# A change to a kernel

A Trainium2 kernel in raw Bass. Each change is traced through the code before it is run; then its result is given, and at the end why.

## The inputs

From the reference program:

~~~python
D_MODEL = 1024
BATCH = 1
SEQ = 1024
DEPTH = 2
HEAD_DIM = 64
A_HEADS = 4
A_QK = 2 * HEAD_DIM
A_V = 2 * HEAD_DIM
A_WIDTH = A_HEADS * A_V
B_HEADS = 8
B_DIM = HEAD_DIM
B_WIDTH = B_HEADS * B_DIM
DILATED_BRANCHES = ((128, 1), (512, 4), (2048, 16))
ATTN_BLOCK = 128
EVEN_IN = 2 * A_HEADS * A_QK + A_WIDTH + 3 * B_WIDTH
C_HEADS = 4
C_DK = D_MODEL // 2 // C_HEADS
C_DV = D_MODEL // C_HEADS
C_GATE_RANK = 16
C_TAU = 16.0
C_CHUNK = 64
ODD_IN = 2 * C_HEADS * C_DK + 2 * C_HEADS * C_DV + C_GATE_RANK
FFN_HIDDEN = -(-8 * D_MODEL // (3 * 256)) * 256
N_EVEN = (DEPTH + 1) // 2
N_ODD = DEPTH // 2
EPS = 1e-6
kernel_name = "hybrid_diffattn_dilated_gla_block"
f32 = jnp.float32
_drawn_inputs = setup_inputs
def setup_inputs(seed: int = 0) -> dict:
    key = jax.random.key(seed)
    ks = jax.random.split(key, 20)
    def w(k, shape, fan_in, gain=1.0):
        return jax.random.normal(k, shape, f32) * (gain * fan_in ** -0.5)
    return {
        "x": jax.random.normal(ks[0], (BATCH, SEQ, D_MODEL), f32),
        "c": jax.random.normal(ks[1], (BATCH, D_MODEL), f32),
        "ada_w": w(ks[2], (DEPTH, D_MODEL, 6 * D_MODEL), D_MODEL, 0.5),
        "ada_b": 0.01 * jax.random.normal(ks[3], (DEPTH, 6 * D_MODEL), f32),
        "norm_g": 1.0 + 0.02 * jax.random.normal(ks[4], (DEPTH, 4, D_MODEL), f32),
        "ev_w_in": w(ks[5], (N_EVEN, D_MODEL, EVEN_IN), D_MODEL),
        "ev_lambda": 0.1 * jax.random.normal(ks[6], (N_EVEN, 4, HEAD_DIM), f32),
        "ev_subln_g": 1.0 + 0.02 * jax.random.normal(ks[7], (N_EVEN, A_V), f32),
        "ev_w_out": w(ks[8], (N_EVEN, A_WIDTH + B_WIDTH, D_MODEL), A_WIDTH + B_WIDTH),
        "od_w_in": w(ks[9], (N_ODD, D_MODEL, ODD_IN), D_MODEL),
        "od_w_g2": w(ks[10], (N_ODD, C_GATE_RANK, C_HEADS * C_DK), C_GATE_RANK),
        "od_b_g2": 0.1 * jax.random.normal(ks[11], (N_ODD, C_HEADS * C_DK), f32),
        "od_head_g": 1.0 + 0.02 * jax.random.normal(ks[12], (N_ODD, C_DV), f32),
        "od_w_out": w(ks[13], (N_ODD, C_HEADS * C_DV, D_MODEL), C_HEADS * C_DV),
        "ffn_w_gate": w(ks[14], (DEPTH, D_MODEL, FFN_HIDDEN), D_MODEL),
        "ffn_w_up": w(ks[15], (DEPTH, D_MODEL, FFN_HIDDEN), D_MODEL),
        "ffn_w_down": w(ks[16], (DEPTH, FFN_HIDDEN, D_MODEL), FFN_HIDDEN),
    }
def setup_inputs(seed=0):
    import zlib
    import numpy as np
    out = dict(_drawn_inputs(seed))
    spreads = {}
    factors = {}
    for name, (base, spread) in spreads.items():
        noise = np.random.default_rng([zlib.crc32(name.encode()), seed]).standard_normal(out[name].shape)
        drawn = base * np.exp(spread * noise) if base else spread * noise
        out[name] = __import__('jax').numpy.asarray(drawn.astype(out[name].dtype))
    for name, factor in factors.items():
        out[name] = (out[name] * factor).astype(out[name].dtype)
    return out
~~~

## The kernel

This version passes the check below. Parts that the changes do not touch are left out, as marked.

~~~python
from contextlib import ExitStack
import math
import numpy as np
import concourse.bass as bass
from concourse import mybir
D = 1024
S = 1024
P = 128
KB = D // P
HALF = S // 2
A_HEADS, B_HEADS, HEAD_DIM = 4, 8, 64
C_HEADS, C_DK, C_DV, C_RANK, C_TAU = 4, 128, 256, 16, 16.0
FFN = 2816
FB = FFN // P
NIN = [24, 25]
EPS = 1e-6
SCORE_SCALE = HEAD_DIM ** -0.5
# ... lines 18 to 25 left out
USE_IN, USE_OUT, USE_FFN = [0, 0], [0, 0], [0, 0]
USE_OUT[0] = NIN[0]
USE_FFN[0] = USE_OUT[0] + 2 * KB
USE_IN[1] = USE_FFN[0] + 2 * FFN_UNITS
USE_OUT[1] = USE_IN[1] + 2 * NIN[1]
# ... lines 31 to 36 left out
def trunk_kernel(nc, xT, cT, weights, ada_w, ada_bT, norm_gT, lam_p, subln_g, w_g2, b_g2, head_g,
# ... lines 38 to 41 left out
    with ctx:
        def sb(name, shape, dt=f32):
            return ctx.enter_context(nc.sbuf_tensor(name, shape, dt))
        def sem(name):
            return ctx.enter_context(nc.semaphore(name))
# ... lines 47 to 54 left out
        h_hi = sb("h_hi", [P, KB, HALF], f32r)
        h_lo = sb("h_lo", [P, KB, HALF], f32r)
        w_raw = sb("w_raw", [P, 2, 1024])
        w_hi = sb("w_hi", [P, 2, 1024], f32r)
        w_lo = sb("w_lo", [P, 2, 1024], f32r)
# ... lines 60 to 69 left out
        ones = sb("ones", [P, P])
# ... lines 71 to 74 left out
        ada_b = sb("ada_b", [P, 96])
        mod = sb("mod", [P, 96])
# ... lines 77 to 79 left out
        ps = ctx.enter_context(nc.psum_tensor("ps", [P, 4096], f32))
        def bank(b, n=512):
            return ps[:, b * 512:b * 512 + n]
# ... lines 83 to 97 left out
        hh, hl = [h_hi, h1_hi], [h_lo, h1_lo]
# ... lines 99 to 105 left out
        bias = arena[:, 14336:16384].rearrange("p (c k) -> p c k", c=2)
# ... lines 107 to 110 left out
        acc_one = rinv[:, 0:2, :].rearrange("p c t -> p (c t)")
# ... lines 112 to 114 left out
        pr = [pr_flat[:, t:t + 2048].rearrange("p (c k) -> p c k", c=2) for t in (0, 2048)]
# ... lines 116 to 130 left out
        mx, nmx, rs = small[:, 0:16], small[:, 16:32], small[:, 32:48]
# ... lines 132 to 143 left out
        hi_done, lo_done = sem("w_hi_done"), sem("w_lo_done")
        unit_used = sem("unit_used")
# ... lines 146 to 153 left out
        ada_used, acc_done, ada_mm, mod_done = sem("ada_used"), sem("ada_summed"), sem("ada_mm"), sem("mod_done")
# ... lines 155 to 158 left out
        ch_done, qk_hi, qk_lo, v_out = sem("chunk_done"), sem("qk_high"), sem("qk_low"), sem("v_copied")
        y_hi, y_stored, y_full = sem("y_high"), sem("y_stored"), sem("y_loaded")
        s_done = [sem("scores0"), sem("scores1")]
        s_read = [sem("scores_read0"), sem("scores_read1")]
        nm_done, exp_done, w_done = sem("neg_max"), sem("exp_done"), sem("weights_done")
        ta_done, ta_free = sem("turned_a"), sem("turned_a_read")
        td_done, td_free = sem("turned_d"), sem("turned_d_read")
        pv_done, o_done = sem("pv_done"), sem("o_read")
# ... lines 167 to 174 left out
        waited = sem("wait_carried")
# ... lines 176 to 204 left out
        LANE = [8, 14]
# ... lines 206 to 215 left out
        def lane_count(kind, n, lane):
            return 1 + sum(g[1] == lane for m in range(n) for g in lanes(kind, m))
        def events(b, t):
            return LANE[0] * min(b, 4) + LANE[1] * max(b - 4, 0) + t
        def chunk_of(c):
            if c < 6:
                return ((0, 0), (1, 0), (0, 1), (1, 1), (2, 0), (2, 1))[c]
            return c // 2, c % 2
        def last_chunk(u):
            return (2, 3, 5)[u] if u < 3 else 2 * u + 1
        def chunk_bank(c):
# ... lines 227 to 232 stand in the diff
        def _(sp):
            sp.sem_inc(st_done, 16)
            sp.dma_start(cs[:, :], cT).then_inc(s_const, 16)
            sp.dma_start(ada_b[:, :], ada_bT).then_inc(s_const, 16)
# ... lines 237 to 254 left out
            def unit(pack, use, s):
                sp.wait_ge(lo_done, use + 1)
                src = weights[pack] if isinstance(pack, int) else weights[bass.ds(pack, 1)].rearrange("u p n -> (u p) n")
                sp.dma_start(w_raw[:, s, :], src).then_inc(raw_full[s], 16)
# ... lines 259 to 262 left out
            def project(half):
                use, n_ada = in_base(1, half), [12, 4][half]
# ... lines 265 to 293 left out
            def attention():
                raw(0)
                raw(1)
                sp.wait_ge(mod_done, 1)
# ... lines 298 to 336 left out
            def gated():
                sp.wait_ge(st_done, 16 * 2 * PAIRS_IN + 16)
                sp.wait_ge(hl_done, 8 * (h_job(1, 0, 1) + 1))
                sp.wait_ge(mod_done, 9)
# ... lines 341 to 352 left out
            for layer in range(2):
# ... lines 354 to 363 left out
                for half in range(2):
                    use = ffn_base(layer, half)
# ... lines 366 to 374 left out
        def _(pool):
            pool.sem_inc(lo_done, 2)
            def lo(use, s):
                pool.wait_ge(hi_done, use + 1)
                pool.tensor_tensor(w_lo[:, s, :], w_raw[:, s, :], w_hi[:, s, :].bitcast(f32),
                                   ALU.subtract).then_inc(lo_done, 1)
# ... lines 381 to 389 left out
            with pool.Fori(0, USE_OUT[1] // 2) as i:
# ... lines 391 to 395 left out
            with pool.Fori(USE_OUT[1] // 2, (USE_FFN[1] + 2 * FFN_UNITS) // 2) as i:
                for s in range(2):
                    lo(2 * i + s, s)
        @block.tensor
# ... lines 400 to 406 stand in the diff
                    if job is not None:
                        pe.wait_ge(hl_done, KB * job + k + 1)
                    if y_new and k == 0:
                        pe.wait_ge(y_full, 64)
                    if y_new and k == HEADS - 1:
# ... lines 412 to 430 stand in the diff
                        if down_before is not None:
                            pe.wait_ge((dn_ev0, dn_ev1)[s], 4 * down_before + j + 1)
                        pe.wait_ge((free0, free1)[s], tiles + 2 * i + j)
                        unit(use + 4 * i + 2 * j + s, (use + s) % 2, 2 * j + s, job if j == s == 0 else None)
            def pairs(layer, phase, half, use, tiles, n, job):
                post, pre = hosted(layer, phase, half)
                if phase == "out":
                    for i in range(PAIRS_OUT):
                        for s in range(2):
                            pe.wait_ge((free0, free1)[s], tiles + i)
                            if layer == 0:
                                unit(use + 2 * i + s, (use + s) % 2, 2 * (i % 2) + s, None, hh[half], hl[half],
                                     y_new=half == i == s == 0)
                            else:
                                unit(use + 2 * i + s, (use + s) % 2, 2 * (i % 2) + s, job if i == s == 0 else None)
# ... lines 446 to 450 left out
                two_pairs(use, tiles, 0, job, {("in", 1, 0): 1, ("ffn", 0, 1): 0, ("ffn", 1, 1): 2}.get((phase, layer, half)))
# ... lines 452 to 454 left out
                if pre:
                    two_pairs(use, tiles, 1, None)
# ... lines 457 to 461 left out
            def mean(layer, kind, half):
                n = stat_job(layer, kind, half)
                if n < 2:
                    pe.wait_ge(sq_done, n + 1)
                    for k in range(KB):
                        mm = pe.matmul(bank((7, 5)[n]), mean_w[:, :], (y3, sq1)[n][:, k, :], start=k == 0, stop=k == KB - 1)
                    mm.then_inc(mean_done, 1)
# ... lines 469 to 473 left out
            def ada_turn(n, groups, acc=ada_acc):
                pe.wait_ge(acc_done, n + 1)
                if n:
                    pe.wait_ge(mod_done, n)
                for g in range(groups):
                    for m in range(KB):
                        mm = pe.matmul(bank(6)[:, g * 8 + m:g * 8 + m + 1], acc[:, g, m * P:(m + 1) * P],
                                       ones[:, 0:1], start=True, stop=True)
                mm.then_inc(ada_mm, 1)
            def turn_v(b, group):
                pe.wait_ge(v_out, 2 * b + 2)
                for lane in range(2):
                    pe.wait_ge((ta_free, td_free)[lane], group)
                    for n in range(4):
                        m = 4 * lane + n
                        mm = pe.transpose(bank(4 + lane)[:, n * P:(n + 1) * P], v_sb[:, m * P:(m + 1) * P], ident[:, :])
                    mm.then_inc((ta_done, td_done)[lane], 1)
            def scores(n, b, slot):
                pe.wait_ge(s_read[0], 8 * b + n + 1)
                pe.wait_ge(s_read[1], 8 * b + n + 1)
                if n == 0:
                    pe.wait_ge(qk_lo, 4 * b + 4)
                W = 256 * ((n + 2) // 2)
                for k0 in range(0, W, 512):
                    w = min(512, W - k0)
                    for term, (q, k) in enumerate(((q_high, k_high), (q_low, k_high), (q_high, k_low))):
                        for c in range(2):
                            rows = slice(64 * c, 64 * c + 64)
                            mm = pe.matmul(ps[:, c * 1024 + k0:c * 1024 + k0 + w],
                                           q[slot][rows, n * P:(n + 1) * P], k[slot][rows, k0:k0 + w],
                                           start=term == 0, stop=term == 2)
                            if term == 2 and k0 + w == W:
                                mm.then_inc(s_done[c], 1)
            def attention_block(kind, b, slot, last=False):
                before = lambda t: events(b, t)
                def turn_weights(n, part=0):
                    count = [lane_count(kind, n, lane) + part for lane in range(2)]
                    if kind == 0:
                        pe.wait_ge(w_done, 8 * b + n + 1 + 1)
                    for c, lane, k0, m in lanes(kind, n):
                        if kind == 1 and k0 != 4 * part:
                            continue
                        if kind == 1:
                            pe.wait_ge(exp_done, 16 * b + 2 * n + c + 1 + 1)
                        pe.wait_ge((ta_free, td_free)[lane], before(count[lane]) + 1)
                        for i in range(m):
                            mm = pe.transpose(bank(4 + lane)[:, i * P:(i + 1) * P],
                                              pr[n % 2][:, c, (k0 + i) * P:(k0 + i + 1) * P], ident[:, :])
                        mm.then_inc((ta_done, td_done)[lane], 1)
                        count[lane] += 1
                def weigh(n):
# ... lines 525 to 532 stand in the diff
                                           v_tok[:, kb, :], start=kb == 0, stop=kb == n)
                    mm.then_inc(pv_done, 1)
                def turn_out():
                    if kind == 0:
                        pe.wait_ge(o_ready, b + 1)
# ... lines 538 to 579 stand in the diff
                pe.wait_ge(free0, T_OUT[1] + 1)
                pe.wait_ge(free1, T_OUT[1] + 1)
                pe.wait_ge(glr_done, 2)
                pe.wait_ge(mod_done, 9)
                with pe.Fori(0, C_HEADS) as h:
                    pe.wait_ge(g_w, 32 * h + 32)
                    pe.wait_ge(g_yt, 4 * h + 1)
                    for n in range(2):
                        mm = pe.matmul(bank(n), wg2[:, :], glr[:, n * 512:(n + 1) * 512], start=True, stop=True)
                    mm.then_inc(g_z, 1)
# ... lines 590 to 592 left out
                    for n in range(4):
                        for i in range(2):
                            for b in range(2):
                                m = 2 * n + i
                                mm = pe.transpose(bank(4 + n)[:, i * 256 + b * P:i * 256 + (b + 1) * P],
                                                  gvr[:, b, m * P:(m + 1) * P], ident[:, :])
                        mm.then_inc(g_vt, 1)
                    pe.wait_ge(g_zread, 2 * h + 2)
                    for j in range(LEVELS + 1):
                        pe.wait_ge(g_x, 8 * h + j + 1)
                        pe.wait_ge(g_pred, 16 * h + 2 * max(0, j - 1) + 1)
                        for n in range(8):
                            t = slice(n * P, (n + 1) * P)
                            a, b = (gx[:, (j - 1) % 2, t], gx[:, (j - 1) % 2, t]) if j else (gk[:, t], gq[:, t])
                            mm = pe.matmul(bank(2 * (j % 2) + n // 4)[:, (n % 4) * P:(n % 4 + 1) * P], a, b,
                                           start=True, stop=True)
                        mm.then_inc(g_s, 1)
                        if j == 1:
                            pe.wait_ge(g_qk_done, 2 * h + 2)
                            for n in range(2):
                                pe.wait_ge(g_vtr, 4 * h + 4)
                                for i in range(4):
                                    m = 4 * n + i
                                    mm = pe.transpose(bank(4 + n)[:, i * P:(i + 1) * P], ke[:, m * P:(m + 1) * P], ident[:, :])
                                mm.then_inc(g_kt, 1)
                    pe.wait_ge(g_pred, 16 * h + 16 + 1)
                    pe.wait_ge(g_ktr, 2 * h + 2)
                    for n in range(8):
# ... lines 621 to 628 left out
                        mm = pe.matmul(bank(4 + n % 2)[:, 0:C_DV], attnT[:, n, :], gv_tok[:, n, :], start=True, stop=n == 0)
                        if n:
                            pe.wait_ge(g_st, 8 * h + n + 1)
                            mm = pe.matmul(bank(4 + n % 2)[:, 0:C_DV], qe[:, t], state, start=False, stop=True)
                        mm.then_inc(g_o, 1)
                    for b in range(2):
                        for n in range(2):
                            pe.wait_ge(g_on, 2 * h + n + 1)
                            for i in range(4):
                                mm = pe.transpose(bank(2 * b + n)[:, i * P:(i + 1) * P],
                                                  go[:, 4 * n + i, b * P:(b + 1) * P], ident[:, :])
                            mm.then_inc(g_ot, 1)
                pe.wait_ge(g_yt, 4 * C_HEADS + 1)
            def down(layer, half):
                use, d = ffn_base(layer, half) + 2 * FB, dn_idx(layer, half)
# ... lines 644 to 647 left out
                def row(i, s, first, last):
                    u = use + 2 * i + s
                    slot = (use + s) % 2
# ... lines 651 to 659 left out
                    for m in range(KB):
                        mm = pe.matmul(bank(m), w_lo[:, slot, cols[m]], a_hi[:, s, :], start=False, stop=last)
# ... lines 662 to 674 left out
            for layer in range(2):
                if layer == 0:
                    attention()
                else:
                    for half in range(2):
                        use = in_base(1, half)
# ... lines 681 to 696 left out
        def _(a):
            for count in (free0, exp_done, ta_free, o_done, g_or):
                a.sem_inc(count, 1)
            def hi_at(base, i, s):
                slot = (base + s) % 2
                a.wait_ge(raw_full[slot], 16 * ((base + s) // 2 + i) + 16)
                a.wait_ge(unit_used, base + 2 * i + s + 1)
                a.activation(w_hi[:, slot, :], w_raw[:, slot, :], ACT.Copy).then_inc(hi_done, 1)
            def hi_u(u):
                a.wait_ge(raw_full[u % 2], 16 * (u // 2) + 16)
                if u > 1:
                    a.wait_ge(ch_done, last_chunk(u - 2) + 1)
                a.activation(w_hi[:, u % 2, :], w_raw[:, u % 2, :], ACT.Copy).then_inc(hi_done, 1)
            def evict(c):
                u, half = chunk_of(c)
                b, j = divmod(u, 3)
                t = slice(half * HALF, (half + 1) * HALF)
                a.wait_ge(ch_done, c + 1)
                if j < 2:
                    a.activation((q_high, k_high)[j][b % 2][:, t], bank(chunk_bank(c)), ACT.Copy).then_inc(qk_hi, 1)
                else:
                    a.activation(v_sb[:, t], bank(chunk_bank(c)), ACT.Copy).then_inc(v_out, 1)
# ... lines 719 to 737 left out
            def root(layer, kind, half):
                a.wait_ge(mean_done, stat_job(layer, kind, half) + 1)
                a.activation(rinv[:, rinv_slot(kind, half), :], bank(5 if stat_job(layer, kind, half) == 1 else 7), ACT.Sqrt, bias=eps_c).then_inc(root_done, 1)
            def write_h(k, src, first_unit, norm=None):
                if k == 0:
                    a.wait_ge(unit_used, first_unit + 2)
                if norm:
# ... lines 745 to 748 left out
                    a.activation(dst[:, k, :], y3[:, k, :], ACT.Identity, bias=mod[:, sh:sh + 1]).then_inc(hh_done, 1)
                else:
                    a.activation(h_hi[:, k, :], src, ACT.Copy).then_inc(hh_done, 1)
# ... lines 752 to 768 left out
            def project(half):
# ... lines 770 to 772 left out
                def pair(i, j):
                    for s in range(2):
                        if half or i:
                            hi_at(base, i, s)
                    a.wait_ge(unit_used, base + 2 * i + 3)
# ... lines 778 to 788 left out
                hi_at(base + 24, 0, 0)
                a.wait_ge(glr_mm, half + 1)
                a.activation(glr[:, half * HALF:(half + 1) * HALF], bank(5), ACT.Copy).then_inc(glr_done, 1)
            def attention():
                a.wait_ge(lam_dot, 2)
                def copy_v(b, group):
# ... lines 795 to 800 stand in the diff
                    def copy_a(dst, m):
                        nonlocal count
# ... lines 803 to 814 stand in the diff
                        if kind == 0:
                            r = r0[:, 2 * n:2 * n + 1]
                            out = bank(6, P)
                            a.activation(junk, out, ACT.Square, scale=r, accum_out=ms[:, n:n + 1])
                            a.activation(o_sb[:, n, :], out, ACT.Copy, scale=r).then_inc(o_done, 1)
                        else:
                            a.wait_ge(w_done, 8 * b + n + 1 + 1)
                            for c in range(2):
# ... lines 823 to 869 stand in the diff
                with a.Fori(0, C_HEADS) as h:
                    a.wait_ge(g_z, h + 1)
                    a.activation(gd, ps[:, 0:1024], ACT.Abs, bias=bg2[:, :]).then_inc(g_zread, 1)
                    a.drain()
                    a.activation(gd, gd, ACT.Exp, scale=-1.0)
                    a.drain()
                    a.activation(gd, gd, ACT.Ln, bias=1.0).then_inc(g_sp, 1)
# ... lines 877 to 880 left out
                    for lv in range(LEVELS):
# ... lines 882 to 884 left out
                        a.activation(v[:, :, 0, :], v[:, :, 0, :], ACT.Exp, scale=-1.0 / C_TAU)
                        a.activation(v[:, :, 1, :], v[:, :, 1, :], ACT.Exp, scale=1.0 / C_TAU)
                        a.drain().then_inc(g_f, 1)
                        if lv == 0:
                            a.activation(qe, gb, ACT.Exp, scale=1.0 / C_TAU).then_inc(g_eb, 1)
                            a.activation(eblast, gb.rearrange("p (n t) -> p n t", t=P)[:, :, P - 1], ACT.Exp, scale=1.0 / C_TAU)\
                                .then_inc(g_eb, 1)
                            a.wait_ge(g_ekd, h + 1)
                            a.activation(ke, ke, ACT.Exp, scale=1.0 / C_TAU).then_inc(g_ek, 1)
# ... lines 894 to 906 left out
                    a.activation(ms, ms, ACT.Sqrt, bias=eps_c, scale=1.0 / C_DV).then_inc(g_root, 1)
# ... lines 908 to 911 left out
            a.activation(lam2, lam2, ACT.Exp).then_inc(lam_exp, 1)
# ... lines 913 to 918 left out
            a.wait_ge(mod_done, 1)
# ... lines 920 to 1005 left out
        def _(v):
# ... lines 1007 to 1019 left out
            def xn(layer, kind, half, k):
                g = 8 * (4 * layer + (0 if kind == 0 else 2)) + k
                v.scalar_tensor_tensor(y3[:, k, :], x[:, k, half * HALF:(half + 1) * HALF], gain[:, g:g + 1],
                                       rinv[:, half, :], ALU.mult, ALU.mult).then_inc(xn_done, 1)
            def h_low(layer, kind, half, k, src=None):
                v.wait_ge(hh_done, 8 * h_job(layer, kind, half) + k + 1)
                dst, high = (hl[half], hh[half]) if (layer, kind) == (0, 0) else (h_lo, h_hi)
                if kind == 1:
                    v.tensor_tensor(h_lo[:, k, :], src[:, k, :], h_hi[:, k, :].bitcast(f32), ALU.subtract).then_inc(hl_done, 1)
                else:
                    sh = 48 * layer + (0 if kind == 0 else 24) + k
                    v.scalar_tensor_tensor(dst[:, k, :], y3[:, k, :], mod[:, sh:sh + 1], high[:, k, :].bitcast(f32),
                                           ALU.add, ALU.subtract).then_inc(hl_done, 1)
# ... lines 1033 to 1035 left out
            def low(layer, kind, half, src=None):
# ... lines 1037 to 1075 left out
            def ada_unit(g, k, s, pair):
                v.wait_ge(ada_full[s], 16 * (pair - 8) + 16)
                v.scalar_tensor_tensor(ada_acc_at(g), ada_raw[:, s, :], cs[:, k:k + 1], ada_acc_at(g),
                                       ALU.mult, ALU.add).then_inc(ada_used, 1)
                v.drain()
            def ada_acc_at(g):
                if isinstance(g, int):
                    return ada_acc[:, g, :]
                return ada_acc[:, bass.ds(g, 1), :].rearrange("p u n -> p (u n)")
# ... lines 1085 to 1091 stand in the diff
                    if g in (1, 2, 4, 5):
                        o = 8 * (4 * layer + {1: 0, 2: 1, 4: 2, 5: 3}[g])
                        v.scalar_tensor_tensor(gain[:, o:o + 8], mod[:, 8 * grp:8 * grp + 8], 1.0, ng[:, o:o + 8],
                                               ALU.add, ALU.mult)
                v.drain().then_inc(mod_done, 1)
            def project(half):
# ... lines 1098 to 1103 left out
                def tile(i, j):
                    v.wait_ge(unit_used, base + 2 * i + 4)
# ... lines 1106 to 1126 left out
                v.drain().then_inc(acc_done, 1)
                columns(7 + half, ada0 // 4, groups)
            def evict(c):
                u, half = chunk_of(c)
                b, j = divmod(u, 3)
                t = slice(half * HALF, (half + 1) * HALF)
                high, lower = ((q_high, q_low), (k_high, k_low))[j]
                v.wait_ge(qk_hi, qk_count(c))
                v.tensor_tensor(lower[b % 2][:, t], bank(chunk_bank(c)), high[b % 2][:, t].bitcast(f32), ALU.subtract)\
                    .then_inc(qk_lo, 1)
            def ada_step(e):
                v.wait_ge(ada_full[e % 2], 16 * (e // 2) + 16)
                if e % 8 == 0:
                    v.tensor_scalar(acc_one, ada_two[:, e % 2, :], cs[:, 0:1], None, ALU.mult).then_inc(ada_used, 1)
                else:
                    v.scalar_tensor_tensor(acc_one, ada_two[:, e % 2, :], cs[:, e % 8:e % 8 + 1], acc_one, ALU.mult, ALU.add)\
                        .then_inc(ada_used, 1)
                if e % 8 == 7:
                    v.drain().then_inc(acc_done, 1)
                else:
                    v.drain()
            def attention():
                def biases(kind):
                    for c in range(kind + 1):
                        v.scalar_tensor_tensor(bias[:, c, :], dist, slope[:, c:c + 1], mask_bias, ALU.mult, ALU.add)
                    v.drain()
                def copy_v(b, group):
# ... lines 1154 to 1159 stand in the diff
                    def copy_d(dst, m):
                        nonlocal count
# ... lines 1162 to 1183 stand in the diff
                                if n > 1:
                                    v.wait_ge(pv_done, 8 * b + n)
                                copy_d(wT[n % 2][c][:, k0:k0 + m, :], m)
                    for n in range(8):
                        a0 = 2 * n
# ... lines 1189 to 1196 stand in the diff
                        v.wait_ge(exp_done, 16 * b + 2 * n + 2 + 1)
                        if kind == 0:
                            v.reciprocal(r0[:, a0:a0 + 2], rs[:, a0:a0 + 2])
                            v.drain()
                            v.scalar_tensor_tensor(coef, r0[:, a0 + 1:a0 + 2], neglam, rs[:, a0:a0 + 1], ALU.mult, ALU.mult)
                            v.drain()
                            K = P * (n + 1)
                            p = pr[n % 2]
                            v.scalar_tensor_tensor(p[:, 0, 0:K], p[:, 1, 0:K], coef, p[:, 0, 0:K], ALU.mult, ALU.add)\
# ... lines 1206 to 1215 stand in the diff
                        v.memset(slope[:, 0:1], 0.5)
                        v.memset(slope[:, 1:2], 0.25)
                    else:
                        v.tensor_scalar(slope, slope, 0.25, None, ALU.mult)
# ... lines 1220 to 1225 stand in the diff
                        v.drain()
                        v.tensor_scalar(ms, ms, 1.0 - LAM_INIT, None, ALU.mult)
                        v.drain()
# ... lines 1229 to 1236 stand in the diff
                                       (t[:, half * HALF:(half + 1) * HALF] for t in (y_st_hi, y_st_lo)))
                        if kind == 0:
                            v.scalar_tensor_tensor(lower, bank(4 + half), sub_g, high.bitcast(f32), ALU.mult, ALU.subtract)\
                                .then_inc((ta_free, td_free)[half], 1)
# ... lines 1241 to 1252 stand in the diff
                v.wait_ge(st_done, 16 * 2 * PAIRS_IN + 16)
                v.memset(attnT, 0.0)
                v.drain()
                chunk = lambda t: t.rearrange("p (n t) -> p n t", t=P)
                with v.Fori(0, C_HEADS) as h:
                    v.wait_ge(g_w, 32 * h + 32)
                    v.wait_ge(g_zread, 2 * h + 1)
                    v.tensor_scalar(gb, ps[:, 0:1024], bg2[:, :], 0.0, ALU.add, ALU.min).then_inc(g_zread, 1)
                    v.wait_ge(g_qk, 32 * h + 32)
                    v.tensor_scalar(gq, gq, C_DK ** -0.5, None, ALU.mult)
# ... lines 1263 to 1266 left out
                    for n in range(8):
                        v.tensor_tensor_scan(gx[:, 0, n * P:(n + 1) * P], ones[:, :], gb[:, n * P:(n + 1) * P], 0.0, ALU.mult, ALU.add)
# ... lines 1269 to 1271 left out
                    def masked(j):
                        v.drain()
                        v.wait_ge(g_s, 8 * h + j + 1)
                        v.sem_inc(waited, 1)
# ... lines 1276 to 1280 left out
                    v.tensor_tensor(chunk(ke), chunk(gb)[:, :, P - 1:P].broadcast_to([P, 8, P]), chunk(gb), ALU.subtract).then_inc(g_ekd, 1)
                    for lv in range(LEVELS):
# ... lines 1283 to 1287 left out
                        if lv == 0:
                            v.wait_ge(g_eb, 2 * h + 2)
                            v.tensor_tensor(qe, qe, gq, ALU.mult).then_inc(g_qk_done, 1)
                            v.wait_ge(g_ek, h + 1)
                            v.tensor_tensor(ke, ke, gk, ALU.mult).then_inc(g_qk_done, 1)
                        masked(lv)
                    masked(LEVELS)
                    for n in range(7):
# ... lines 1296 to 1298 left out
                        else:
                            v.sem_inc(waited, 1)
                            v.drain()
                            v.wait_ge(g_o, 8 * h + n + 1)
                            v.scalar_tensor_tensor(state, state, eblast[:, n:n + 1], bank(6 + n % 2)[:, 0:C_DV],
                                                   ALU.mult, ALU.add).then_inc(g_st, 1)
# ... lines 1305 to 1313 left out
                    for b in range(2):
                        for n in range(2):
                            v.wait_ge(g_ot, 4 * h + 2 * b + n + 1)
                            dst = yT[:, bass.ds(2 * h + b, 1), n * 512:(n + 1) * 512].rearrange("p u t -> p (u t)")
                            v.scalar_tensor_tensor(dst, bank(2 * b + n), hg[:, b:b + 1], gvr[:, b, n * 512:(n + 1) * 512],
                                                   ALU.mult, ALU.mult).then_inc(g_yt, 1)
# ... lines 1320 to 1326 left out
            for i in range(2):
                v.tensor_tensor_reduce(out=junk[:, 64 * i:64 * i + 64], in0=lamv[:, 128 * i:128 * i + 64], in1=lamv[:, 128 * i + 64:128 * i + 128],
                                       scale=1.0, scalar=0.0, op0=ALU.mult, op1=ALU.add, accum_out=lam2[:, i:i + 1])
# ... lines 1330 to 1418 left out
    x, c, ada_w, ada_b, norm_g = (np.asarray(t) for t in (x, c, ada_w, ada_b, norm_g))
# ... lines 1420 to 1437 left out
    copies = (d <= 128).astype(int) + ((d % 4 == 0) & (d <= 512)) + (d % 16 == 0)
# ... lines 1439 to 1466 left out
~~~

## The check

Each version is built for the chip and then run in the instruction-level simulator with its race detector on. The run must end, and the outputs must be finite and agree with the reference within bounds. A version can fail by a data race, a semaphore race, a deadlock, NaN or inf, wrong values, a read of memory that it has not written, or a refusal by the build. The simulator fills memory that was never written with NaN and refuses most reads of bytes that still belong to an earlier tile.

## Change 1, to the kernel above

~~~diff
--- before.py
+++ after.py
@@ -227,6 +227,7 @@
             return 7 if c >= 6 or c % 2 == 0 else 6
         def qk_count(c):
             return 4 * (c // 6) + c % 6 + 1
+        ADA_COL = 448
         def v_count(c):
             return 2 * (c // 6) + c % 6 - 3
         @block.sync
@@ -400,7 +401,7 @@
         def _(pe):
             pe.sem_inc(unit_used, 2)
             pe.sem_inc(pv_done, 1)
-            def unit(use, s, b, job=None, high=h_hi, low=h_lo, y_new=False, done=unit_used):
+            def unit(use, s, b, job=None, high=h_hi, low=h_lo, y_new=False, done=unit_used, ada=None):
                 pe.wait_ge(hi_done, use + 1)
                 for k in range(KB):
                     w = w_hi[:, s, k * P:(k + 1) * P]
@@ -412,19 +413,43 @@
                         pe.wait_ge(blk_done, HEADS + 1)
                     pe.matmul(bank(b), w, high[:, k, :], start=k == 0, stop=False)
                     pe.matmul(bank(b), w, low[:, k, :], start=False, stop=False)
+                    if ada is not None:
+                        ada_column(ada, k)
                 pe.wait_ge(lo_done, use + 3)
                 for k in range(KB):
                     mm = pe.matmul(bank(b), w_lo[:, s, k * P:(k + 1) * P], high[:, k, :], start=False, stop=k == KB - 1)
                 mm.then_inc(done, 1)
-            def chunk(c):
-                u, half = chunk_of(c)
+            def chunk_bank_free(c):
                 if c > 1:
                     before = c - 2 if c < 7 else c - 1
                     if before % 6 < 4:
                         pe.wait_ge(qk_lo, qk_count(before))
                     else:
                         pe.wait_ge(v_out, v_count(before))
-                unit(u, u % 2, chunk_bank(c), half if c in (0, 2) else None, hh[half], hl[half], done=ch_done)
+            def chunk(c, ada=None):
+                u, half = chunk_of(c)
+                chunk_bank_free(c)
+                unit(u, u % 2, chunk_bank(c), half if c in (0, 2) else None, hh[half], hl[half], done=ch_done, ada=ada)
+            def chunk_part(c, part):
+                u, half = chunk_of(c)
+                if part == 0:
+                    chunk_bank_free(c)
+                    pe.wait_ge(hi_done, u + 1)
+                if part == 2:
+                    pe.wait_ge(lo_done, u + 3)
+                w, h = ((w_hi, hh), (w_hi, hl), (w_lo, hh))[part]
+                for k in range(KB):
+                    mm = pe.matmul(bank(7), w[:, u % 2, k * P:(k + 1) * P], h[half][:, k, :],
+                                   start=part == k == 0, stop=part == 2 and k == KB - 1)
+                if part == 2:
+                    mm.then_inc(ch_done, 1)
+            def ada_column(n, m):
+                if m == 0:
+                    pe.wait_ge(acc_done, n + 1)
+                    pe.wait_ge(mod_done, n)
+                mm = pe.matmul(bank(6)[:, ADA_COL + m:ADA_COL + m + 1], acc_one[:, m * P:(m + 1) * P], ones[:, 0:1], start=True, stop=True)
+                if m == KB - 1:
+                    mm.then_inc(ada_mm, 1)
             def two_pairs(use, tiles, i, job, down_before=None):
                 for j in range(2):
                     for s in range(2):
@@ -525,8 +550,6 @@
                     pe.wait_ge(ta_free, before(lane_count(kind, n + 1, 0)) + 1)
                     pe.wait_ge(td_free, before(lane_count(kind, n + 1, 1)) + 1)
                     pe.wait_ge(o_done, 8 * b + n + 1)
-                    if n == 0 and b:
-                        pe.wait_ge(mod_done, min(b, 6) + 1)
                     for c in range(1 if kind == 0 else 2):
                         for kb in range(n + 1):
                             mm = pe.matmul(bank(6)[:, c * P:(c + 1) * P], wT[n % 2][c][:, kb, :],
@@ -538,42 +561,53 @@
                     else:
                         pe.wait_ge(o_done, 8 * b + 8 + 1)
                     for lane in range(2):
-                        pe.wait_ge((ta_free, td_free)[lane], before(LANE[kind] + (not last)))
+                        pe.wait_ge((ta_free, td_free)[lane], before(LANE[kind]))
                         for n in range(4):
                             mm = pe.transpose(bank(4 + lane)[:, n * P:(n + 1) * P], o_sb[:, 4 * lane + n, :], ident[:, :])
                         mm.then_inc((ta_done, td_done)[lane], 1)
-                scores(1, b, slot)
+                ahead = 6 * (b + 1)
                 for n in range(8):
                     if kind == 1:
                         turn_weights(n)
+                        if n == 7 and not last:
+                            chunk_part(ahead + 4, 2)
                         if n:
                             weigh(n - 1)
                     if n < 6:
                         scores(n + 2, b, slot)
                     if kind == 0:
                         turn_weights(n)
+                        if n == 7:
+                            chunk_part(ahead + 4, 2)
                         if n:
                             weigh(n - 1)
                     elif n > 3:
                         turn_weights(n, 1)
-                    if n < 6 and not last:
-                        chunk(6 * (b + 1) + n)
-                        if (b, n) == (6, 5):
-                            pe.drain().then_inc(unit_used, 24)
+                    if not last:
+                        if 0 < n < 5:
+                            chunk(ahead + n - 1, b if n == 1 and 0 < b < 7 else None)
+                        elif n in (5, 6):
+                            chunk_part(ahead + 4, n - 5)
+                if not last:
+                    scores(0, b + 1, 1 - slot)
                 weigh(7)
                 if not last:
-                    turn_v(b + 1, before(LANE[kind]))
-                    scores(0, b + 1, 1 - slot)
+                    for part in range(3):
+                        chunk_part(ahead + 5, part)
+                    if b == 6:
+                        pe.drain().then_inc(unit_used, 24)
+                    scores(1, b + 1, 1 - slot)
                 turn_out()
+                if not last:
+                    turn_v(b + 1, before(LANE[kind] + 1))
             def attention():
                 for c in range(6):
                     chunk(c)
                 turn_v(0, 1)
                 scores(0, 0, 0)
+                scores(1, 0, 0)
                 for b in range(HEADS):
                     attention_block(b // 4, b, b % 2, b == HEADS - 1)
-                    if b < 6:
-                        ada_turn(b + 1, 1, acc_one.rearrange("p (g n) -> p g n", g=1))
                 pe.wait_ge(ta_free, 4 * sum(LANE) + 1)
                 pe.wait_ge(td_free, 4 * sum(LANE) + 1)
             def gated():
@@ -795,6 +829,12 @@
                     a.wait_ge(pv_done, 8 * b + 1)
                     a.wait_ge(ta_done, group)
                     a.activation(v_tok[:, 0:4, :], bank(4).rearrange("p (m q) -> p m q", q=P), ACT.Copy).then_inc(ta_free, 1)
+                def exps(b, n):
+                    for c in range(2):
+                        a.wait_ge(nm_done, 8 * b + n + 1)
+                        K = P * (n + 1)
+                        a.activation(pr[n % 2][:, c, 0:K], pr[n % 2][:, c, 0:K], ACT.Exp, bias=nmx[:, 2 * n + c:2 * n + c + 1],
+                                     accum_out=rs[:, 2 * n + c:2 * n + c + 1]).then_inc(exp_done, 1)
                 def block_(kind, b, slot, last):
                     before = lambda t: events(b, t)
                     count = 1
@@ -803,12 +843,6 @@
                         count += 1
                         a.wait_ge(ta_done, before(count))
                         a.activation(dst, bank(4)[:, 0:m * P].rearrange("p (m q) -> p m q", q=P), ACT.Copy).then_inc(ta_free, 1)
-                    def exps(n):
-                        for c in range(2):
-                            a.wait_ge(nm_done, 8 * b + n + 1)
-                            K = P * (n + 1)
-                            a.activation(pr[n % 2][:, c, 0:K], pr[n % 2][:, c, 0:K], ACT.Exp, bias=nmx[:, 2 * n + c:2 * n + c + 1],
-                                         accum_out=rs[:, 2 * n + c:2 * n + c + 1]).then_inc(exp_done, 1)
                     def output(n):
                         a.drain()
                         a.wait_ge(pv_done, 8 * b + n + 1 + 1)
@@ -823,47 +857,54 @@
                                 op = a.activation(o_sb[:, n, 64 * c:64 * c + 64], bank(6)[:, 192 * c:192 * c + 64], ACT.Copy,
                                                   scale=r0[:, 2 * n + c:2 * n + c + 1])
                             op.then_inc(o_done, 1)
-                    exps(0)
                     def copies(n):
                         for c, lane, k0, m in lanes(kind, n):
                             if lane == 0:
                                 if n > 1:
                                     a.wait_ge(pv_done, 8 * b + n)
                                 copy_a(wT[n % 2][c][:, k0:k0 + m, :], m)
-                    exps(1)
+                    exps(b, 1)
                     for n in range(1, 8):
                         copies(n - 1)
                         if n > 1:
                             output(n - 2)
                         if n < 7:
-                            exps(n + 1)
-                        if n < 7 and not last:
-                            evict(6 * (b + 1) + n - 1)
-                        if n == 3 and not last:
+                            exps(b, n + 1)
+                        if 1 < n < 6 and not last:
+                            evict(6 * (b + 1) + n - 2)
+                        if n == 4 and not last:
                             hi_u(3 * b + 5)
-                        if n in (5, 7) and b < 6:
-                            hi_u(3 * b + 6 + n // 6)
-                        if n == 7 and b == 6:
-                            hi_at(USE_OUT[0], 0, 0)
-                            hi_at(USE_OUT[0], 0, 1)
+                        if n == 6 and b < 6:
+                            hi_u(3 * b + 6)
                     if kind == 0:
                         load_sqrt()
+                    copies(7)
                     output(6)
-                    copies(7)
+                    if not last:
+                        evict(6 * (b + 1) + 4)
                     output(7)
                     if kind == 0:
                         a.drain()
                         a.activation(ms, ms, ACT.Sqrt, bias=eps_c, scale=1.0 / P).then_inc(sub_root, 1)
                     if not last:
-                        copy_v(b + 1, before(LANE[kind]))
+                        exps(b + 1, 0)
+                        evict(6 * (b + 1) + 5)
+                    if b < 6:
+                        hi_u(3 * b + 7)
+                    elif b == 6:
+                        hi_at(USE_OUT[0], 0, 0)
+                        hi_at(USE_OUT[0], 0, 1)
                     if 0 < b < HEADS - 1:
                         a.wait_ge(y_stored, 32 * b)
                     for half in range(2):
-                        a.wait_ge((ta_done, td_done)[half], before(LANE[kind] + (not last)))
+                        a.wait_ge((ta_done, td_done)[half], before(LANE[kind]))
                         dst = hh[half][:, b, :] if last else y_st_hi[:, half * HALF:(half + 1) * HALF]
                         a.activation(dst, bank(4 + half), ACT.Copy if kind else ACT.Identity,
                                      **({} if kind else {"scale": sub_g})).then_inc(y_hi, 1)
+                    if not last:
+                        copy_v(b + 1, before(LANE[kind] + 1))
                 copy_v(0, 1)
+                exps(0, 0)
                 for b in range(HEADS):
                     block_(b // 4, b, b % 2, b == HEADS - 1)
             def gated():
@@ -1085,7 +1126,8 @@
             def columns(n, first, groups):
                 v.wait_ge(ada_mm, n + 1)
                 w = 8 * groups
-                v.tensor_tensor(mod[:, 8 * first:8 * first + w], bank(6, w), ada_b[:, 8 * first:8 * first + w], ALU.add)
+                col = 6 * 512 + (ADA_COL if 0 < n < 7 else 0)
+                v.tensor_tensor(mod[:, 8 * first:8 * first + w], ps[:, col:col + w], ada_b[:, 8 * first:8 * first + w], ALU.add)
                 v.drain()
                 for grp in range(first, first + groups):
                     layer, g = divmod(grp, 6)
@@ -1154,6 +1196,21 @@
                     v.wait_ge(pv_done, 8 * b + 1)
                     v.wait_ge(td_done, group)
                     v.tensor_copy(v_tok[:, 4:8, :], bank(5).rearrange("p (m q) -> p m q", q=P)).then_inc(td_free, 1)
+                def biased(kind, b, n):
+                    for c in range(2):
+                        K = P * (n + 1)
+                        col = 2 * n + c
+                        v.wait_ge(s_done[c], 8 * b + n + 1)
+                        if n > 1:
+                            v.wait_ge(ta_done, events(b, lane_count(kind, n - 1, 0)))
+                            v.wait_ge(td_done, events(b, lane_count(kind, n - 1, 1)))
+                        v.sem_inc(waited, 1)
+                        v.tensor_tensor_reduce(out=pr[n % 2][:, c, 0:K], in0=ps[:, c * 1024:c * 1024 + K],
+                                               in1=bias[:, c if kind else 0, 1024 - K:1024], scale=SCORE_SCALE,
+                                               scalar=-3.0e38, op0=ALU.add, op1=ALU.max,
+                                               accum_out=mx[:, col:col + 1]).then_inc(s_read[c], 1)
+                    v.drain()
+                    v.tensor_scalar(nmx[:, 2 * n:2 * n + 2], mx[:, 2 * n:2 * n + 2], -1.0, None, ALU.mult).then_inc(nm_done, 1)
                 def block_(kind, b, last=False):
                     before = lambda t: events(b, t)
                     count = 1
@@ -1162,22 +1219,6 @@
                         count += 1
                         v.wait_ge(td_done, before(count))
                         v.tensor_copy(dst, bank(5)[:, 0:m * P].rearrange("p (m q) -> p m q", q=P)).then_inc(td_free, 1)
-                    def biased(n):
-                        for c in range(2):
-                            K = P * (n + 1)
-                            col = 2 * n + c
-                            v.wait_ge(s_done[c], 8 * b + n + 1)
-                            if n > 1:
-                                v.wait_ge(ta_done, before(lane_count(kind, n - 1, 0)))
-                                v.wait_ge(td_done, before(lane_count(kind, n - 1, 1)))
-                            v.sem_inc(waited, 1)
-                            v.tensor_tensor_reduce(out=pr[n % 2][:, c, 0:K], in0=ps[:, c * 1024:c * 1024 + K],
-                                                   in1=bias[:, c if kind else 0, 1024 - K:1024], scale=SCORE_SCALE,
-                                                   scalar=-3.0e38, op0=ALU.add, op1=ALU.max,
-                                                   accum_out=mx[:, col:col + 1]).then_inc(s_read[c], 1)
-                        v.drain()
-                        v.tensor_scalar(nmx[:, 2 * n:2 * n + 2], mx[:, 2 * n:2 * n + 2], -1.0, None, ALU.mult).then_inc(nm_done, 1)
-                    biased(0)
                     def copies(n):
                         for c, lane, k0, m in lanes(kind, n):
                             if lane == 1:
@@ -1189,8 +1230,8 @@
                         if n and kind == 1:
                             copies(n - 1)
                         if n < 7:
-                            biased(n + 1)
-                        if n == 0 and 0 < b < 7:
+                            biased(kind, b, n + 1)
+                        if n == 2 and 0 < b < 7:
                             columns(b, b + 1, 1)
                         if n and kind == 0:
                             copies(n - 1)
@@ -1206,10 +1247,11 @@
                                 .then_inc(w_done, 1)
                         else:
                             v.reciprocal(r0[:, a0:a0 + 2], rs[:, a0:a0 + 2]).then_inc(w_done, 1)
-                        if 0 < n < 5 and not last:
-                            evict(6 * (b + 1) + n - 1)
+                        if 1 < n < 6 and not last:
+                            evict(6 * (b + 1) + n - 2)
                         if b < 6:
-                            ada_step(8 * b + n)
+                            for e in ((), (), (0, 1), (2, 3), (4,), (5,), (6,), (7,))[n]:
+                                ada_step(8 * b + e)
                     copies(7)
                     if b == 3:
                         v.wait_ge(tab_full, 48)
@@ -1220,6 +1262,7 @@
                     v.drain()
                     if not last:
                         biases((b + 1) // 4)
+                        biased((b + 1) // 4, b + 1, 0)
                     if kind == 0:
                         v.wait_ge(sub_root, b + 1)
                         v.reciprocal(ms, ms)
@@ -1229,8 +1272,6 @@
                         v.tensor_tensor(o_sb, o_sb, ms.rearrange("p (n u) -> p n u", u=1).broadcast_to([P, 8, P]), ALU.mult)
                     if kind == 0:
                         v.drain().then_inc(o_ready, 1)
-                    if not last:
-                        copy_v(b + 1, before(LANE[kind]))
                     for half in range(2):
                         v.wait_ge(y_hi, 2 * b + half + 1)
                         high, lower = ((hh[half][:, b, :], hl[half][:, b, :]) if last else
@@ -1241,12 +1282,15 @@
                         else:
                             v.tensor_tensor(lower, bank(4 + half), high.bitcast(f32), ALU.subtract)\
                                 .then_inc((ta_free, td_free)[half], 1)
+                    if not last:
+                        copy_v(b + 1, before(LANE[kind] + 1))
                     v.drain().then_inc(blk_done, 1)
                 v.wait_ge(tab_full, 32)
                 v.memset(slope, 0.25)
                 v.drain()
                 biases(0)
                 copy_v(0, 1)
+                biased(0, 0, 0)
                 for b in range(HEADS):
                     block_(b // 4, b, b == HEADS - 1)
             def gated():
~~~

### Trace

1. The hunks, in order:
   - `ADA_COL = 448` names a column of bank 6.
   - `unit` gains `ada`. `chunk_part` splits a bank 7 chunk into three. `ada_column` writes `bank(6)[:, 448+m]` and raises `ada_mm`.
   - `weigh` loses its `mod_done` wait.
   - `turn_out` now precedes `turn_v(b+1)`. Scores 0 and 1 of the next block move forward, and `ada_turn` leaves attention.
   - ACT: `exps(b,n)` is hoisted, evictions and `hi_u` come later, and `copy_v` comes last.
   - DVE: `columns` reads column 448 for n 1..6 and moves to n == 2. `biased` is hoisted, and `evict`, `ada_step` and `copy_v` move.

2. Lane counts after the swap. For b=0, kind 0, `LANE[0]` is 8: event 1 is `turn_v(0,1)` and events 2..7 are weights. `turn_out` waits `before(8)`=8, which is seven releases plus the initial one, and becomes event 8. ACT waits `ta_done` >= 8 for it. `turn_v` waits 9 and becomes event 9. Block 1's first weights wait events(1,1)+1 = 8+1+1 = 10. All agree. For b=7, `before(14)` is the same value as in the old form.

3. Can the early scores overwrite scores still being read? `scores(0,b+1)` waits `s_read` at 8(b+1)+1, so the eighth reduction of block b is done. `scores(1,b+1)` waits one more, given by `biased(...,b+1,0)`, which DVE reaches after `copies(7)` and `biases`. That path needs PE's `scores(0,b+1)`, already issued. Closed by the `s_read` waits.

4. Does `biased(b+1,0)` overwrite `pr[0]` before the transposes of n=6 have read it? It waits `s_done` of scores issued after `turn_weights(7)`, and the Trainium skill's TensorE page states that MATMULs start and complete in program order. `pr[1]` closes the same way with `scores(1,b+1)`. `rs[:,0:2]` is rewritten by `exps(b+1,0)` only after `nm_done`, and DVE used the old values at n=0.

5. Chunk 4 split, b=0: c=10, u=5. Part 0 at n=5 waits `qk_lo` >= `qk_count(9)` = 8, from DVE `evict(9)` at n=5, and `hi_done` >= 6, from ACT `hi_u(5)` at n=4. `hi_u(5)` waits `ch_done` >= 8, met by chunk 7 at PE n=2. Only c=10 uses bank 7 until part 2 at n=7, with start at k=0 of part 0 and stop in part 2. Sound. Chunk 11 waits `v_out` >= `v_count(10)` = 3, from ACT `evict(10)`, placed after `output(6)` and before `output(7)`, so it does not need weigh(7). No cycle.

6. `v_sb` and `v_tok`: `turn_v(1)` waits `v_out` >= 4, both evictions. `copy_v(1)` waits `pv_done` >= 9, which is the initial 1 plus eight weighs. At b=6 the drain lifts `unit_used` to 26 after chunk_part(ahead+5), and `hi_at(24,...)` needs 25 and 26. Reached.

7. `o_sb` and `ms`: block b+1's `output(0)` follows ACT's waits on both lanes of `turn_out`, and for kind 0 `turn_out` follows `o_ready`. Closed.

8. Adaptive sums. At b=1, PE `ada_column(1,0)` waits `acc_done` >= 2, given by step 7 of block 0, and `mod_done` >= 1. It raises `ada_mm` to 2. DVE `columns(1,2,1)` waits 2 and reads `ps[:, 3520:3528]`. `acc_one` is rewritten by `ada_step(8)` only after that. At b=6, `ada_mm` reaches 7 and `columns(6,7,1)` reads it; the later n=7,8 use column 0 in both writer and reader. Counts and values agree. The SP order for the two loads of `ada_two` is in lines 298 to 336, left out, so a cycle there cannot be shown.

9. Who else touches bank 6 at that time? At b=1, n=1, PE runs `weigh(0)`, `scores(3)`, then `chunk(12, 1)`, whose k loop writes `bank(6)[:, 448..455]`. `weigh(0)` raised `pv_done`. ACT at n=2 does `output(0)`, which waits `pv_done` >= 8b+2 = 10 and reads `bank(6, P)` twice on all 128 partitions. Is there a PE wait between that read and `ada_column`? `scores(3)` waits `s_read`, raised by DVE for `biased(2)`. The chunk waits bank 7's release, `hi_done`, `acc_done` and `mod_done`. None of these follows from `output(0)`: `o_done` >= 8b+2 is first waited in `weigh(1)`, at n=2. `hi_done` for unit 6 came from the previous block. The PE write and the ACT read of bank 6 are unordered.

10. Do disjoint columns, 0..127 against 448..455, close it? The Trainium skill's PSUM page says that two engines on one bank and the same 32-partition quadrant collide even at disjoint columns, and that guarding goes by bank. Both accesses cover every quadrant. `ADA_COL` therefore separates bytes only.

11. The read side. DVE `columns` at n=2 waits only for `ada_mm`. For kind 1, b=4, DVE's `copies(1)` comes before `columns`, so the `td_free` count that `weigh(1)` needs can be there already. `weigh(1)` also waits `o_done` >= 34, from `output(0)`, not from `mod_done`. PE can then write columns 0..255 of bank 6 while DVE reads 448..455. ACT's `output(0)` read is likewise not ordered with `columns`.

12. Did the former code order these? `ada_turn(b+1)` stood after `turn_out`, which waited `o_ready` or `o_done` 8b+9, so every ACT read of bank 6 was over. The deleted `if n == 0 and b: pe.wait_ge(mod_done, min(b, 6) + 1)` kept `weigh(0)` behind DVE's column read. Both orders are gone, with nothing in their place. Elsewhere the kernel orders even two readers of one bank: DVE's `g_zread` wait comes ahead of its read of `ps[:, 0:1024]`.

13. Weighing. Lane counts, the split chunk, score reuse and numerical contents hold. The fault is bank 6 shared by PE, ACT and DVE with no order, first met in block 1 between `ada_column` and `output(0)`, and repeated to block 6. Whether the accesses overlap depends on timing, but the ordering is missing on every schedule. What remains uncertain is whether the detector goes by bank or by byte; by byte the columns are disjoint. The forecast is a data race in the form of a PSUM bank conflict.

Verdict before the run: it fails with a data race (chance of passing: 27 in 100).

### Result

The version failed with a data race.

~~~text
PsumBankConflict: PSUM bank conflict (core 0): Activation READ(ps) and the earlier PE WRITE(ps) both use PSUM bank 6, partitions 0-31, and nothing orders them: the earlier instruction is PE instruction #528 and engine Activation is only synchronized with PE instructions through #516.
Prior Instruction I-1490 :  PE Matmult out=[dt.float32@ps_set+3523:[[4096, 128], [1, 1]]] in=[dt.float32@ones_set:[[128, 128], [1, 1]], dt.float32@rinv_set+384:[[1536, 128], [1, 128]]] start_tensor_calc=True stop_tensor_calc=True tile_size=(128, 128) tile_position=(0, 0) 
Current Instruction I-9066 : ACT Activation wait:S[pv_done]>=10 out=[dt.float32@arena_set+20480:[[20736, 128], [1, 128]], dt.float32@small_set+64:[[128, 128], [1, 1]]] in=[dt.float32@ps_set+3072:[[4096, 128], [1, 128]], 0, dt.float32@small_set+48:[[128, 128], [1, 1]], 0] func=ActivationFunctionType.Square 
~~~

## Trying a fix

Step 9 found it: PE #528 writes `ps+3523`, column 451, while Activation, synchronized through #516, waits only `pv_done>=10` before reading column 0. Steps 11 and 12 add DVE's read. `ada_column` must wait for `output(0)`, and `weigh(1)` for `columns`, in blocks 1 to 6.

~~~diff
--- before.py
+++ after.py
@@ -448,4 +448,5 @@
                     pe.wait_ge(acc_done, n + 1)
                     pe.wait_ge(mod_done, n)
+                    pe.wait_ge(o_done, 8 * n + 1 + 1)
                 mm = pe.matmul(bank(6)[:, ADA_COL + m:ADA_COL + m + 1], acc_one[:, m * P:(m + 1) * P], ones[:, 0:1], start=True, stop=True)
                 if m == KB - 1:
@@ -551,4 +552,6 @@
                     pe.wait_ge(td_free, before(lane_count(kind, n + 1, 1)) + 1)
                     pe.wait_ge(o_done, 8 * b + n + 1)
+                    if n == 1 and 0 < b < 7:
+                        pe.wait_ge(mod_done, b + 1)
                     for c in range(1 if kind == 0 else 2):
                         for kb in range(n + 1):
~~~

Bank 6 now passes in a chain: `weigh(0)`, `output(0)`, `ada_column`, `columns`, `weigh(1)`, `output(1)`. The new `o_done` count is 8b+2 and `mod_done` reaches b+1. `output(0)` needs only `weigh(0)` and earlier work; `columns` needs scores 3 and the column sums, both issued before `weigh(1)`. So no cycle shows. The left-out SP load order, or a later conflict hidden by this one, remains the risk, and it is the smaller weight. Chance of passing: 83 in 100.

The patched version passed the check.

The run confirms the new order in the simulator; the patched version was not run on a chip. The patch cures the fault and gives up the overlap of the rest of the first chunk with `output(0)`. The cause asks for `weigh(1)` to wait "for `columns`, in blocks 1 to 6". In blocks 1 to 3 `turn_weights(2)` already waits for `w_done` 8b+4, raised after `columns`; the new wait adds order in blocks 4 to 6. No run tested either hunk alone.

## Why change 1 failed

The deciding rule, from the Trainium skill's PSUM page and matched by the message, goes by bank and 32-partition quadrant. Before the change, the place of `ada_turn` after `turn_out` and the `mod_done` wait in `weigh(0)` kept these uses apart. That page also says a collision on the chip raises an error and corrupts reads, so a chip would be harmed whenever the two overlap in time (not run).

The trace in hindsight. The forecast was right, and step 9 decided it. One detail there is false: "PE runs `weigh(0)`, `scores(3)`, then `chunk(12, 1)`". Block 1 is kind 0, so the code runs `scores(3)`, `turn_weights(1)`, `weigh(0)`, then the chunk; the missing order is unchanged. Step 12's "with nothing in their place" is too wide: in blocks 1 to 3 the `w_done` wait of `turn_weights(2)` keeps `weigh(1)` behind `columns`, and only in blocks 4 to 6 is that order missing. Step 13's doubt, whether the detector goes "by bank or by byte", is settled: it goes by bank and partitions. Step 11's second fault, DVE's `columns` unordered with `weigh(1)` in kind 1 and with `output(0)`, was not reported, and the patched version orders both. Step 8 left a cycle in the left-out loads open; the passing run met none.

To carry over. When a small PSUM result is moved into spare columns of a bank that other engines use, or to another place in the loop, check order by bank and quadrant in both directions: the write after the other engines' earlier uses, and their next uses after its own read.
